# A change to a kernel

A Trainium2 kernel in raw Bass. Each change is traced through the code before it is run; then its result is given, and at the end why.

## The inputs

From the reference program:

~~~python
D_MODEL = 2048
BATCH = 1
SEQ = 256
DEPTH = 1
HEAD_DIM = 128
N_ATT_HEADS = 8
N_KV_GROUPS = 2
HEADS_PER_GROUP = N_ATT_HEADS // N_KV_GROUPS
ATT_WIDTH = N_ATT_HEADS * HEAD_DIM
KV_WIDTH = N_KV_GROUPS * HEAD_DIM
N_CONV_GROUPS = 8
CONV_WIDTH = N_CONV_GROUPS * HEAD_DIM
MIX_WIDTH = ATT_WIDTH + CONV_WIDTH
N_MIX_GROUPS = N_ATT_HEADS + N_CONV_GROUPS
N_BRANCH = 3
CMP_BLOCK = 32
CMP_STRIDE = 16
CMP_HIDDEN = 512
SLC_BLOCK = 64
N_SELECT = 16
WINDOW = 512
Q_BLOCK = 128
CONV_K = 3
PEER_HEADS = 8
N_KEYS = 128
N_EXPERTS = N_KEYS * N_KEYS
PEER_QDIM = 256
PEER_HALF = PEER_QDIM // 2
PEER_TOPK = 16
TOKEN_CHUNK = 128
ALPHA = (2.0 * DEPTH) ** 0.25
BETA = (8.0 * DEPTH) ** -0.25
LN_EPS = 1e-5
RMS_EPS = 1e-6
NEG_INF = -1e30
FORCE_BONUS = 1e4
SPLIT_SIZES = (ATT_WIDTH, KV_WIDTH, KV_WIDTH, KV_WIDTH, KV_WIDTH, KV_WIDTH, KV_WIDTH,
               N_ATT_HEADS * N_BRANCH, CONV_WIDTH, CONV_WIDTH, CONV_WIDTH)
IN_WIDTH = sum(SPLIT_SIZES)
def setup_inputs(seed: int = 0) -> dict:
    key = jax.random.key(seed)
    ks = jax.random.split(key, 24)
    L, D = DEPTH, D_MODEL
    nrm = lambda k, shape, sc: jax.random.normal(k, shape, jnp.float32) * sc
    col_scale = np.concatenate([
        np.ones(ATT_WIDTH), np.ones(KV_WIDTH), np.full(KV_WIDTH, BETA), np.ones(KV_WIDTH),
        np.full(KV_WIDTH, BETA), np.ones(KV_WIDTH), np.full(KV_WIDTH, BETA),
        np.ones(N_ATT_HEADS * N_BRANCH), np.full(CONV_WIDTH, BETA), np.ones(CONV_WIDTH),
        np.ones(CONV_WIDTH)]).astype(np.float32)
    return {
        'x': nrm(ks[0], (BATCH, SEQ, D), 1.0),
        'w_in': nrm(ks[1], (L, D, IN_WIDTH), D ** -0.5) * jnp.asarray(col_scale),
        'cmp_k_pos': nrm(ks[2], (L, CMP_BLOCK, HEAD_DIM), 0.1),
        'cmp_k_w1': nrm(ks[3], (L, CMP_BLOCK * HEAD_DIM, CMP_HIDDEN), (CMP_BLOCK * HEAD_DIM) ** -0.5),
        'cmp_k_b1': nrm(ks[4], (L, CMP_HIDDEN), 0.01),
        'cmp_k_w2': nrm(ks[5], (L, CMP_HIDDEN, HEAD_DIM), CMP_HIDDEN ** -0.5),
        'cmp_v_pos': nrm(ks[6], (L, CMP_BLOCK, HEAD_DIM), 0.1),
        'cmp_v_w1': nrm(ks[7], (L, CMP_BLOCK * HEAD_DIM, CMP_HIDDEN), (CMP_BLOCK * HEAD_DIM) ** -0.5),
        'cmp_v_b1': nrm(ks[8], (L, CMP_HIDDEN), 0.01),
        'cmp_v_w2': nrm(ks[9], (L, CMP_HIDDEN, HEAD_DIM), CMP_HIDDEN ** -0.5),
        'conv_w': nrm(ks[10], (L, CONV_K, CONV_WIDTH), 0.5),
        'head_norm_g': 1.0 + nrm(ks[11], (L, MIX_WIDTH), 0.02),
        'w_out': nrm(ks[12], (L, MIX_WIDTH, D), BETA * MIX_WIDTH ** -0.5),
        'ln1_g': 1.0 + nrm(ks[13], (L, D), 0.02),
        'ln1_b': nrm(ks[14], (L, D), 0.01),
        'w_query': nrm(ks[15], (L, D, PEER_HEADS * PEER_QDIM), D ** -0.5),
        'sub_keys': nrm(ks[16], (L, PEER_HEADS, 2, N_KEYS, PEER_HALF), PEER_HALF ** -0.5),
        'expert_u': nrm(ks[17], (L, N_EXPERTS, D), D ** -0.5),
        'expert_v': nrm(ks[18], (L, N_EXPERTS, D), BETA),
        'ln2_g': 1.0 + nrm(ks[19], (L, D), 0.02),
        'ln2_b': nrm(ks[20], (L, D), 0.01),
    }
def setup_inputs(seed=0):
    import zlib
    import numpy as np
    out = dict(_drawn_inputs(seed))
    spreads = {}
    factors = {'cmp_k_pos': 3.051, 'cmp_k_b1': 31.207, 'cmp_v_b1': 2.96, 'ln2_g': 8.508, 'ln2_b': 16.746}
    for name, (base, spread) in spreads.items():
        noise = np.random.default_rng([zlib.crc32(name.encode()), seed]).standard_normal(out[name].shape)
        drawn = base * np.exp(spread * noise) if base else spread * noise
        out[name] = __import__('jax').numpy.asarray(drawn.astype(out[name].dtype))
    for name, factor in factors.items():
        out[name] = (out[name] * factor).astype(out[name].dtype)
    return out
~~~

## The kernel

This version passes the check below. Parts that the changes do not touch are left out, as marked.

~~~python
import concourse.bass as bass
from concourse import mybir
F32 = mybir.dt.float32
F32R = mybir.dt.float32r
BF16 = mybir.dt.bfloat16
U32 = mybir.dt.uint32
ALU = mybir.AluOpType
ACT = mybir.ActivationFunctionType
AX = mybir.AxisListType
P = 128
D = 2048
SEQ = 256
KC = D // P
# ... lines 14 to 19 left out
GATE0 = KV0 + 6 * 256
U0 = GATE0 + 3 * NH
B0 = U0 + CONV_W
C0 = B0 + CONV_W
NCMP = (SEQ - 32) // 16 + 1
CHID = 512
NKEY = 128
TOPK = 16
NU = 16
RU = 8
RV = 7
AHEAD = 4
EARLY_V = 4
# ... lines 33 to 39 stand in the diff
LEAD = 3
G_TOK = 8
NG_T = P // G_TOK
PICKS = (P, P - 2 * TOPK)
IDS_AT = {(0, 4): 1, (8, 9): 10, (9, 1): 11, (9, 9): 12, (10, 1): 13, (10, 9): 14, (11, 1): 15}
IDS_AT.update({(n, 1): n + 1 for n in range(1, 9)})
HOT0_AT = {180 + 5 * b // 2: b for b in range(NG_T)}
HOT1_AT = {14 * TOPK + 5 + 3 * b // 2: b for b in range(NG_T)}
HTW = SEQ + 2
TCOL = (slice(0, P), slice(P + 2, SEQ + 2))
JOBS = [(0, (0,)), (1, (0,)), (0, (1,)), (1, (1,))] + [(h, (0, 1)) for h in range(2, PH)]
QBANK = (4, 2)
SBANK = (7, 6)
# ... lines 53 to 92 left out
def build(nc, x, w_in, cmp_k_pos, cmp_k_w1, cmp_k_b1, cmp_k_w2, cmp_v_pos, cmp_v_w1, cmp_v_b1, cmp_v_w2,
# ... lines 94 to 103 left out
    def at(name, shape, dt, offset=None):
        n = 2 if dt is BF16 else 4
        for s in shape[1:]:
            n *= s
        if offset is None:
            offset, top[0] = top[0], top[0] + (n + 31) // 32 * 32
        assert offset + n <= nc.sbuf_usable_end, name
        return nc.alloc_sbuf_tensor_at(name, shape, dt, offset=offset)
    K = 1024
# ... lines 113 to 121 left out
    oc = o_ring + 16 * K
    top[0] = oc + 128 * K
    xh = at("xh", [P, 2, D], F32, oc + 16 * K)
    mix_hi = at("mix_hi", [P, KC, SEQ], F32R, oc + 32 * K)
    mix_lo = at("mix_lo", [P, KC, SEQ], F32R, oc + 48 * K)
    pos = [oc + 64 * K]
    def tmp(name, shape, dt=F32):
# ... lines 129 to 133 left out
        assert pos[0] <= oc + 112 * K, name
# ... lines 135 to 164 left out
    assert pos[0] <= oc + 96 * K, pos[0] - oc
    pos[0] = oc + 96 * K
# ... lines 167 to 169 left out
    sq = at("sq", [P, 8, SEQ], F32, oc + 108 * K)
    w1_ring = at("w1_ring", [P, 5, 2, CHID], F32, oc + 108 * K)
    blk = at("blk", [P, 32, 30], F32, o_qT)
    blk_hl = at("blk_hl", [P, 2, 32, 64], F32R, oc + 32 * K)
    hraw = at("hraw", [62, 2, CHID], F32, oc + 48 * K)
    hid = at("hid", [32, 2, CHID], F32, oc + 52 * K)
    hidT = at("hidT", [P, 2, 4, 32], F32, oc + 56 * K)
    w2 = at("w2", [P, 2, 4, HD], F32, oc + 58 * K)
    gw_hl = at("gw_hl", [P, KC, 64], F32R, oc + 48 * K)
    gw = at("gw", [P, KC, 24], F32, oc + 52 * K)
    g_raw = at("g_raw", [56, SEQ], F32, oc + 54 * K)
    hT = at("hT", [P, KC, HTW], F32, o_act)
    mixr = at("mixr", [P, KC, P], F32, o_act + 16 * K + 512)
    skeys = at("skeys", [P, 16, P], F32, oc + 64 * K)
    ln_g = at("ln_g", [P, D], F32, oc + 118 * K)
    ln_b = at("ln_b", [P, D], F32, oc + 56 * K)
    wo_ring = at("wo_ring", [P, 4, 4, 512], F32, o_ring)
    wq_ring = [at(f"wq_ring{i}", [P, 4, 4, 512], F32, (oc + 64 * K, oc + 32 * K)[i]) for i in range(2)]
    scores = at("scores", [P, 16, 2, NKEY], F32, oc + 112 * K)
    rpos = [oc + 104 * K]
    def rtmp(name, shape, dt=F32):
# ... lines 191 to 195 left out
        assert rpos[0] <= oc + 112 * K, name
# ... lines 197 to 210 left out
    eid = at("eid", [P, NU, TOPK], U32, o_lo)
    b_val = at("b_val", [P, NU, TOPK], F32, o_lo + 1 * K)
    b_id = at("b_id", [P, 2, NU, TOPK], F32, o_lo + 2 * K)
    u_dot = at("u_dot", [P, NU, TOPK], F32, o_lo + 4 * K)
    gate = at("gate", [P, NU, TOPK], F32, o_lo + 5 * K)
    n_max = at("n_max", [P, NU], F32, o_lo + 6 * K)
    g_sum = at("g_sum", [P, NU], F32, o_lo + 6 * K + 64)
    g_inv = at("g_inv", [P, NU], F32, o_lo + 6 * K + 128)
    l2st = at("l2st", [P, 2, 4, 6], F32, o_lo + 6 * K + 192)
    l2mv = at("l2mv", [P, 2, 2], F32, o_lo + 6 * K + 384)
# ... lines 221 to 225 left out
    pickT = at("pickT", [P, 2, 3, P], F32, o_lo + 6 * K + 512)
    hot1 = at("hot1", [P, 2, G_TOK, FD], F32, o_lo + 9 * K + 512)
    hot2 = at("hot2", [P, 2, G_TOK, NKEY], F32, o_act + 8 * K)
    dense0 = at("dense0", [P, FD, P], F32, oc + 96 * K)
    dense1 = [at("dense1a", [P, FA, P], F32, oc + 116 * K), at("dense1b", [P, FD - FA, P], F32, oc + 16 * K)]
    y0 = at("y0", [P, D], F32, oc + 96 * K)
    skT = at("skT", [P, 16, P], F32, oc + 96 * K)
    o_u = o_act + 16 * K + 512
    u_home = [o_u + 16 * K, o_u + 24 * K] + [o_ring + 8 * K * i for i in range(4)] + [o_u, o_u + 8 * K]
    v_home = [oc + 64 * K + 8 * K * i for i in range(4)] + [oc + 32 * K, oc + 40 * K, o_act]
    u_slot = [at(f"u_slot{i}", [P, D], F32, u_home[i]) for i in range(RU)]
    v_slot = [at(f"v_slot{i}", [P, D], F32, v_home[i]) for i in range(RV)]
# ... lines 238 to 244 stand in the diff
    iota_row = at("iota_row", [P, FD], F32)
    iota16 = iota_key[:, 0:16]
    eps = at("eps", [P, 2], F32)
    warm = at("warm", [P, 1], F32)
    lnst = at("lnst", [P, 2, 4, 6], F32)
    lnmv = at("lnmv", [P, 2, 2], F32)
    lnrs = at("lnrs", [P, 2], F32)
    st2 = at("st2", [P, 2, 2], F32)
    params = at("params", [P, 136], F32)
    lncol = params[:, 104:136]
    psum_all = nc.alloc_psum_tensor("psum_all", [P, 8, 512], F32)
    bank = [psum_all[:, i, :] for i in range(8)]
    names = """s_ident s_const s_small s_cw2 s_skeys s_lnrow s_ln2row s_out
        tr_done tr_hi tr_lo params_T params_ok s_gw gw_hi_ok gw_ready gate_mm graw_ok gateT_mm gsum_ok gate_sig gates_ok
        blk_raw blk_hi_ok blk_ready hid_mm hraw_ok hsum_mm hid_ready hidT_mm hidT_ok cmp_mm cmp_ok
        hi_done lo_done slot_used acc_act acc_dve
        qk_done biased exps probs_ready pt_done pt_act pt_dve o_done y_att
        squared y_conv norm_mm rms_ok mixf_ready mix_hi_ok mix_ready
# ... lines 263 to 269 stand in the diff
    s_wh = [nc.alloc_semaphore(f"s_wh{i}") for i in range(4)]
    s_w1 = [nc.alloc_semaphore(f"s_w1_{i}") for i in range(5)]
    s_wa = [nc.alloc_semaphore(f"s_wa{i}") for i in range(4)]
    s_wb = [nc.alloc_semaphore(f"s_wb{i}") for i in range(4)]
    s_u = [nc.alloc_semaphore(f"s_u{i}") for i in range(RU)]
    s_v = [nc.alloc_semaphore(f"s_v{i}") for i in range(RV)]
    s_d = [nc.alloc_semaphore(f"s_d{i}") for i in range(RD)]
    def bview(i, *shape):
        n = 1
        for s in shape:
            n *= s
        names_ = "abc"[:len(shape)]
        if len(shape) == 1:
# ... lines 283 to 294 left out
        before = [m for m in range(n) if JOBS[m][0] % 2 == JOBS[n][0] % 2]
# ... lines 296 to 306 left out
    def _(sp):
        def load_x(q):
            sp.dma_start(xh[:, :, 512 * q:512 * q + 512], x_v[:, :, 512 * q:512 * q + 512]).then_inc(s_x[q], 16)
        def load_tile(n):
            t, hh = divmod(n, 2)
            g, kind = (t - 2) // 10, kind_of(t)
            rows = slice(8 * hh, 8 * hh + 8)
            if n >= 4:
                sp.wait_ge(S["lo_done"], chunk_end(n - 4))
            if kind in "KV":
                for b in range(2):
                    sp.dma_start(w_ring[:, n % 4, :, 128 * b:128 * b + 128], kv_v["KV".index(kind), g, b][:, rows, :]
# ... lines 319 to 321 left out
            for m in range(2):
                sp.dma_start(w_ring[:, n % 4, 4 * m:4 * m + 4, :], win_v[:, 8 * hh + 4 * m:8 * hh + 4 * m + 4, col:col + 256]
                             ).then_inc(s_w[n % 4], 16)
        for n in range(2):
            for m in range(2):
                load_x(2 * n + m)
                sp.dma_start(w_ring[:, n, 4 * m:4 * m + 4, :], win_v[:, 8 * n + 4 * m:8 * n + 4 * m + 4, KV0:KV0 + 256]
# ... lines 329 to 331 left out
        def load_wq(j, q):
            for n in range(2):
                sp.dma_start(wq_ring[j % 2][:, q, 2 * n:2 * n + 2, :],
                             wq_v[:, 4 * q + 2 * n:4 * q + 2 * n + 2, 512 * j:512 * j + 512]
                             ).then_inc((s_wa, s_wb)[j % 2][q], 16)
        for j in range(4):
            for r in range(4):
                sp.wait_ge(S["lo_done"], chunk_end(2 * TILES + 4 * j + r - 4))
                k = KORD[j][4 * r]
                for m in range(2):
                    sp.dma_start(wo_ring[:, r, 2 * m:2 * m + 2, :],
                                 wout_v[:, k + 2 * m:k + 2 * m + 2, 512 * j:512 * j + 512]).then_inc(s_w[r], 16)
                if j == 2:
                    sp.wait_ge(S["sk_mm"], 4)
                    sp.wait_ge(S["y_conv"], 4)
                    sp.wait_ge(S["norm_mm"], 8)
                    load_wq(0, r)
        sp.wait_ge(S["slot_used"], N_ITEMS)
        sp.dma_start(ln_b[:, :], ln1_b.partition_broadcast(P).rearrange("p a d -> p (a d)")).then_inc(S["s_lnb"], 16)
        for q in range(3):
            load_wq(1, q)
        sp.wait_ge(S["h1_ok"], 1)
        load_wq(1, 3)
        for j in range(2, 4):
            for q in range(4):
                sp.wait_ge(S["wq_used"], 4 * (j - 2) + q + 1)
                load_wq(j, q)
        for f in range(FD):
            if f < RD:
                sp.wait_ge(S["dots_done"], TOPK * NU - RU + f + 1)
            else:
# ... lines 363 to 368 stand in the diff
        sp.wait_ge(S["final_ok"], 1)
        sp.dma_start(out_v[:, 0, :], y0[:, :]).then_inc(S["s_out"], 16)
        for q in range(4):
            sp.wait_ge(S["final_ok"], q + 2)
            sp.dma_start(out_v[:, 1, 512 * q:512 * q + 512], xh[:, 1, 512 * q:512 * q + 512]).then_inc(S["s_out"], 16)
        sp.wait_ge(S["s_out"], 16 * 5)
    @block.gpsimd
    def _(pool):
        nc.gpsimd.memset(ident[:, :], 0.0)
        pool.drain()
        nc.gpsimd.affine_select(out=ident[:, :], in_=ident[:, :], compare_op=ALU.not_equal, fill=1.0,
                                base=0, pattern=[[-1, P]], channel_multiplier=1).then_inc(S["s_ident"], 1)
# ... lines 381 to 406 left out
        nc.gpsimd.iota(iota_row[:, :], [[1, FD]], base=NKEY - FD, channel_multiplier=0, **kw)
# ... lines 408 to 411 left out
        nc.gpsimd.tensor_scalar(distc[:, :, :], distc[:, :, :], -15.5, None, ALU.add)
# ... lines 413 to 443 left out
        def gather_u(n, k):
# ... lines 445 to 451 left out
            if m >= RU:
                pool.wait_ge(S["dots_done"], m - RU + 1)
            nc.gpsimd.indirect_dma_start(out=u_slot[m % RU][:, :], out_offset=None, in_=expert_u[0],
                                         in_offset=bass.IndirectOffsetOnAxis(ap=eid[:, n, k:k + 1], axis=0)
                                         ).then_inc(s_u[m % RU], 16)
        def gather_v(n, k):
            m = TOPK * n + k
            if m == 0:
                pool.wait_ge(S["wq_used"], 12)
            if m == EARLY_V:
                pool.wait_ge(S["wq_used"], 16)
            if RV <= m < PE_PICKS + RV:
# ... lines 464 to 469 stand in the diff
                                             bounds_check=ROWS - 1, oob_is_err=False).then_inc(s_v[m % RV], 16)
            else:
                nc.gpsimd.indirect_dma_start(out=v_slot[m % RV][:, :], out_offset=None, in_=expert_v[0], in_offset=src
                                             ).then_inc(s_v[m % RV], 16)
        for m in range(TOPK * AHEAD):
            gather_u(m // TOPK, m % TOPK)
            if m == TOPK * AHEAD - 9:
                for k in range(EARLY_V):
                    gather_v(0, k)
        sent = TOPK * AHEAD
        for m in range(EARLY_V, TOPK * NU):
            while sent < min(TOPK * NU, TOPK * AHEAD + (m + 1) * 13 // 10):
                gather_u(sent // TOPK, sent % TOPK)
                sent += 1
            if m == PE_PICKS:
                while sent < TOPK * NU:
# ... lines 486 to 489 left out
    def _(pe):
# ... lines 491 to 511 left out
        def transpose_unit(u):
# ... lines 513 to 516 left out
            for kk in range(2):
                for t in range(2):
                    col = 128 * (2 * u + kk)
                    ins = nc.tensor.transpose(bank[4 + u % 4][:, 256 * kk + 128 * t:256 * kk + 128 * t + 128],
                                              xh[:, t, col:col + 128], ident[:, :])
            ins.then_inc(S["tr_done"], 1)
        def c_slot(q):
            n = C(q)
            kv, j = divmod(q, 32)
# ... lines 526 to 536 left out
        def hid_sum(kv):
            pe.wait_ge(S["hraw_ok"], kv + 1)
            nc.tensor.matmul(bank[(2, 4)[kv]][0:30, :], ident[0:62, 32:62], hraw[0:62, kv, :], start=False, stop=True,
                             skip_group_check=True).then_inc(S["hsum_mm"], 1)
        def hid_transposes():
            pe.wait_ge(S["hid_ready"], 2)
            for kv in range(2):
                for m in range(4):
                    o = bank[5][:, 128 * kv + 32 * m:128 * kv + 32 * m + 30]
                    ins = nc.tensor.transpose(o, hid[0:30, kv, 128 * m:128 * m + 128], ident[0:30, 0:30])
# ... lines 547 to 565 left out
        def gate_transposes():
            pe.wait_ge(S["graw_ok"], 1)
            for t in range(2):
                ins = nc.tensor.transpose(bank[7][:, 64 * t:64 * t + 56], g_raw[0:56, 128 * t:128 * t + 128], ident[0:56, 0:56])
# ... lines 570 to 588 left out
        def transpose_probs(g, r):
            pe.wait_ge(S["probs_ready"], R * g + r + 1)
            for b in range(2):
                for c in range(2):
                    nc.tensor.transpose(bank[4][:, 256 * b + 128 * c:256 * b + 128 * c + 128],
                                        sc1[:, b, 128 * c:128 * c + 128], ident[:, :])
            for b in range(2):
                nc.tensor.transpose(bank[5][:, 128 * b:128 * b + 128], sc0[:, b, :], ident[:, :])
            for t in range(2):
                ins = nc.tensor.transpose(bank[5][0:16, 256 + 128 * t:384 + 128 * t], scc[:, t, :], ident[:, :])
# ... lines 599 to 633 left out
        def transpose_row(t, k0, k1, b):
            for k in range(k0, k1):
                ins = nc.tensor.transpose(bank[b][:, 128 * (k - k0):128 * (k - k0) + 128],
                                          xh[:, t, 128 * k:128 * k + 128], ident[:, :])
            ins.then_inc(S["yt_mm"], 1)
        def query_mm(n, c, k):
            h, ts = JOBS[n]
            j = h // 2
            cols = slice(0 if 0 in ts else P + 2, SEQ + 2 if 1 in ts else P + 2)
            if k % 4 == 0:
                pe.wait_ge((s_wa, s_wb)[j % 2][k // 4], 32 * (j // 2 + 1))
            ins = nc.tensor.matmul(bank[QBANK[h % 2] + c][:, cols],
                                   wq_ring[j % 2][:, k // 4, k % 4, 256 * (h % 2) + 128 * c:256 * (h % 2) + 128 * c + 128],
                                   hT[:, k, cols], start=(k == 0), stop=(k == KC - 1), skip_group_check=True)
# ... lines 648 to 682 left out
        nc.tensor.transpose(bank[2][:, 0:104], prow[0:104, :], ident[0:104, 0:104])
        nc.tensor.transpose(bank[2][:, 104:136], lnrow[0:32, :], ident[0:32, 0:32]).then_inc(S["params_T"], 1)
# ... lines 685 to 720 left out
        for j in range(4):
# ... lines 722 to 732 left out
            for i in range(KC):
# ... lines 734 to 739 left out
                if j == 1 and i < 4:
                    for a in range(4):
                        ins = nc.tensor.transpose(bank[2 + i][:, 128 * a:128 * a + 128], skeys[:, 4 * i + a, :], ident[:, :])
# ... lines 743 to 775 left out
        def transpose_stats(t, b):
            pe.wait_ge(S["std_ok"], t + 1)
            pe.wait_ge(S["mean_ok"], t + 1)
            nc.tensor.transpose(bank[b][0:2, 0:P], st2[:, t, :], ident[:, :]).then_inc(S["st_mm"], 1)
# ... lines 780 to 806 left out
        def pick_transposes(t):
            pe.wait_ge(S["coef_ok"], (PH, NU - 2)[t])
            n = PICKS[t]
            units = slice(PH * t, PH * t + n // TOPK)
            for i, src in enumerate((b_id[:, 0, units, :], b_id[:, 1, units, :], b_val[:, units, :])):
                ins = nc.tensor.transpose(bank[2 + t][0:n, P * i:P * i + P], src.rearrange("p n k -> p (n k)"), ident[:, :])
            ins.then_inc(S["pick_mm"], 1)
        def dense_rows(t, b):
            g, n = NG_T * t + b, PICKS[t]
            pe.wait_ge(S["hot_ok"], g + 1)
            if g >= 2:
                pe.wait_ge(S["dense_ok"], g - 1)
            for i in range(G_TOK):
                ins = nc.tensor.matmul(bank[4 * t + g % 2][:, FD * i:FD * i + FD], hot2[0:n, g % 2, i, :], hot1[0:n, g % 2, i, :],
                                       start=True, stop=True, skip_group_check=True)
            ins.then_inc(S["dense_mm"], 1)
        def dense_mm(t, f):
# ... lines 824 to 831 stand in the diff
        for m in range(PE_PICKS):
            n, k = divmod(m, TOPK)
            if k == 0:
                pe.wait_ge(S["diag_ok"], n + 1)
            if m == 80:
                pick_transposes(0)
            if m % 2 and 93 <= m < 93 + 2 * NG_T:
                dense_rows(0, (m - 93) // 2)
            if m == V0_PICKS:
                for q in range(4):
                    ins = nc.tensor.matmul(bank[4 + q][:, :], ident_a[:, :], xh[:, 0, 512 * q:512 * q + 512],
                                           start=False, stop=True)
                ins.then_inc(S["t0_part"], 1)
                pe.wait_ge(S["dense_ok"], NG_T)
                pe.wait_ge(S["pick_ok"], 2)
            if m == V0_PICKS - 2:
                pick_transposes(1)
            if m >= V0_PICKS + 4:
                if m == V0_PICKS + 4:
                    pe.wait_ge(S["part_ok"], 1)
                dense_rows(1, m - V0_PICKS - 4)
            pe.wait_ge(s_v[m % RV], 16 * (m // RV + 1))
            for q in range(4):
                ins = nc.tensor.matmul(bank[(4 if n < PH else 0) + q][:, :], diag[:, n % 2, k, :],
                                       v_slot[m % RV][:, 512 * q:512 * q + 512], start=(m in (0, V0_PICKS)), stop=False)
            ins.then_inc(S["v_used"], 1)
        for b in range(TOPK - 4, NG_T):
            dense_rows(1, b)
        pe.wait_ge(S["dense_ok"], 2 * NG_T)
        for q in range(4):
            nc.tensor.matmul(bank[4 + q][:, :], ident[:, :], sum0[:, 512 * q:512 * q + 512], start=True, stop=False)
        for f in range(FD + LEAD):
            if f < FD:
                pe.wait_ge(s_d[f % RD], 16 * (f // RD + 1))
# ... lines 866 to 871 stand in the diff
        def hi_to(end):
            while at_item[0] < end:
                n = at_item[0]
                key = ORDER[n]
                if key[0] == "C":
                    if key[1] % 2 == 0:
                        act.wait_ge(s_w1[key[1] // 2 % 5], 16 * (key[1] // 10 + 1))
                elif key[0] == "T" and n < 8:
                    if n % 2 == 0:
                        act.wait_ge(s_wh[n // 2], 16)
                elif key[2] % 4 == 0:
                    m = 2 * key[1] + key[2] // 4 if key[0] == "T" else 2 * TILES + 4 * key[1] + key[2] // 4
                    act.wait_ge(s_w[m % 4], 32 * chunk_loads(m))
                if n >= RING:
                    act.wait_ge(S["slot_used"], n - RING + 1)
                nc.scalar.activation(w_hi[:, n % RING, :], raw_item(n), ACT.Copy).then_inc(S["hi_done"], 1)
                at_item[0] += 1
        def transpose_hi(u):
            act.wait_ge(S["tr_done"], u + 1)
            nc.scalar.activation(act_hi[:, 2 * u:2 * u + 2, :], bview(4 + u % 4, 2, SEQ), ACT.Copy
                                 ).then_inc(S["tr_hi"], 1)
        def tile_out(t, dst, src, scale=1.0):
            act.wait_ge(S["slot_used"], done(t))
            nc.scalar.activation(dst, src, ACT.Copy, scale=scale).then_inc(S["acc_act"], 1)
# ... lines 896 to 908 left out
        def block_hi(kv):
            act.wait_ge(S["blk_raw"], kv + 1)
            nc.scalar.activation(blk_hl[:, kv, :, 0:30], blk[:, :, :], ACT.Copy).then_inc(S["blk_hi_ok"], 1)
        def hidden_raw(kv):
            act.wait_ge(S["hid_mm"], kv + 1)
            nc.scalar.activation(hraw[0:62, kv, :], bank[(2, 4)[kv]][0:62, :], ACT.Copy).then_inc(S["hraw_ok"], 1)
# ... lines 915 to 933 left out
        def probs_out(g, r):
            act.wait_ge(S["pt_done"], R * g + r + 1)
            nc.scalar.activation(pT1[:, :, :, :].rearrange("p b c t -> p (b c t)"), bank[4][:, :], ACT.Copy
                                 ).then_inc(S["pt_act"], 1)
        def att_out(g, r):
# ... lines 939 to 941 left out
            nc.scalar.activation(y_sb[:, r, :], bank[6][:, 0:SEQ], ACT.Copy).then_inc(S["y_att"], 1)
# ... lines 943 to 952 left out
        def inverse_rms(n):
            nc.scalar.activation(sq[:, 2 * n:2 * n + 2, :], sq[:, 2 * n:2 * n + 2, :], ACT.Exp, scale=-0.5
# ... lines 955 to 958 left out
        def mix_att(g):
            act.wait_ge(S["mixf_ready"], (1, 2)[g])
            nc.scalar.activation(mix_hi[:, R * g:R * g + R, :], y_sb[:, 0:4, :], ACT.Copy).then_inc(S["mix_hi_ok"], 1)
        def mix_conv(g, b0, b1, count):
            act.wait_ge(S["mixf_ready"], count)
            nc.scalar.activation(mix_hi[:, NH + R * g + b0:NH + R * g + b1, :], y_sb[:, 4 + b0:4 + b1, :], ACT.Copy
# ... lines 965 to 973 left out
        nc.scalar.activation(gw_hl[:, :, 0:24], gw[:, :, :], ACT.Copy).then_inc(S["gw_hi_ok"], 1)
        hi_to(20)
        block_hi(1)
        for t in range(2, TILES):
            for c in range(8):
# ... lines 979 to 981 left out
                if (t, c) == (3, 7):
                    act.wait_ge(S["gate_mm"], 1)
                    nc.scalar.activation(g_raw[0:56, :], bank[3][0:56, 0:SEQ], ACT.Copy).then_inc(S["graw_ok"], 1)
# ... lines 985 to 1062 left out
        for n in range(4):
            hi_to(O(1, 4 + n))
            act.wait_ge(S["sk_mm"], n + 1)
            nc.scalar.activation(skT[:, 4 * n:4 * n + 4, :].rearrange("p a n -> p (a n)"), bank[2 + n][:, :],
                                 ACT.Copy).then_inc(S["sk_ok"], 1)
        hi_to(N_ITEMS)
        nc.scalar.activation(ident_a[:, :], ident[:, :], ACT.Copy, scale=ALPHA)
        table_of(ACT.Sqrt)
        def row_out(t, k0, k1, b, ready):
            act.wait_ge(S["yt_mm"], ready)
            for k in range(k0, k1):
                ins = nc.scalar.activation(hT[:, k, TCOL[t]], bank[b][:, 128 * (k - k0):128 * (k - k0) + 128], ACT.Copy,
                                           scale=lncol[:, k:k + 1])
# ... lines 1076 to 1079 left out
        def stats_out(t, b):
            act.wait_ge(S["st_mm"], t + 1)
            nc.scalar.activation(stT[0:2, t, :], bank[b][0:2, 0:P], ACT.Copy).then_inc(S["stT_ok"], 1)
        def query_out(n):
            h, ts = JOBS[n]
            b = h % 2
            cols = slice(0 if 0 in ts else P + 2, SEQ + 2 if 1 in ts else P + 2)
            sem, count = query_done(n)
            act.wait_ge(S[sem], count)
            nc.scalar.activation(qp[:, b, :, cols], psum_all[:, QBANK[b]:QBANK[b] + 2, cols], ACT.Copy
                                 ).then_inc(S["qp_ok"], 1)
        def gb_out(n):
            b = JOBS[n][0] % 2
            act.wait_ge(S["gb_mm"], gb_count(n))
            nc.scalar.activation(gb[0:2, b, :].rearrange("p (c n) -> p c n", c=2),
                                 psum_all[0:2, QBANK[b]:QBANK[b] + 2, 384:512], ACT.Copy).then_inc(S["gb_ok"], 1)
        def score_out(n):
# ... lines 1097 to 1100 left out
            nc.scalar.activation(scores[:, 2 * h + ts[0]:2 * h + ts[-1] + 1, :, :],
                                 bview(SBANK[h % 2], 2, 2, NKEY)[:, ts[0]:ts[-1] + 1, :, :], ACT.Copy
# ... lines 1103 to 1109 left out
        def expo_gate(n):
            act.wait_ge(S["ids_ok"], n + 2)
            nc.scalar.activation(b_val[:, n, :], b_val[:, n, :], ACT.Exp, bias=n_max[:, n:n + 1],
                                 scale=lnrs[:, n // PH:n // PH + 1], accum_out=g_sum[:, n:n + 1]).then_inc(S["exp_ok"], 1)
        def gelu_unit(n):
            act.wait_ge(S["dots_done"], TOPK * (n + 1))
            nc.scalar.activation(u_dot[:, n, :], u_dot[:, n, :], ACT.Gelu_apprx_tanh).then_inc(S["gelu_ok"], 1)
        def diagonals(n):
            act.wait_ge(S["coef_ok"], n + 1)
            if n >= 2:
                act.wait_ge(S["v_used"], TOPK * (n - 1))
            for k in range(TOPK):
                ins = nc.scalar.activation(diag[:, n % 2, k, :], ident[:, :], ACT.Copy, scale=gate[:, n, k:k + 1])
            ins.then_inc(S["diag_ok"], 1)
        def root(t):
            act.wait_ge(S["var2_ok"], t + 1)
            nc.scalar.activation(l2rs[:, t:t + 1], l2mv[:, t, 1:2], ACT.Sqrt, bias=eps2[:, 0:1]
# ... lines 1127 to 1142 left out
        def picks_out(t):
            act.wait_ge(S["pick_mm"], t + 1)
            n = PICKS[t]
            nc.scalar.activation(pickT[0:n, t, :, :].rearrange("p a t -> p (a t)"), bank[2 + t][0:n, 0:3 * P], ACT.Copy
                                 ).then_inc(S["pick_ok"], 1)
        def dense_out(t, b):
            g = NG_T * t + b
            act.wait_ge(S["dense_mm"], g + 1)
            cols = slice(G_TOK * b, G_TOK * b + G_TOK)
            src = bview(4 * t + g % 2, G_TOK, FD).rearrange("p t f -> p f t")
            if t == 0:
                nc.scalar.activation(dense0[:, :, cols], src, ACT.Copy
                                     ).then_inc(S["dense_ok"], 1)
            else:
                nc.scalar.activation(dense1[0][:, :, cols], src[:, 0:FA, :], ACT.Copy)
                nc.scalar.activation(dense1[1][:, :, cols], src[:, FA:FD, :], ACT.Copy
                                     ).then_inc(S["dense_ok"], 1)
# ... lines 1160 to 1185 left out
                diagonals(8)
            dense_out(0, b)
        unit(13)
        picks_out(1)
        act.wait_ge(S["t0_part"], 1)
        for q in range(4):
            ins = nc.scalar.activation(sum0[:, 512 * q:512 * q + 512], bank[4 + q][:, :], ACT.Copy)
        ins.then_inc(S["part_ok"], 1)
        expo_gate(14)
        expo_gate(15)
        for b in range(NG_T):
            if b == 8:
# ... lines 1198 to 1203 stand in the diff
    def _(dve):
        V = nc.vector
        at_item = [0]
        def lo_to(end):
            while at_item[0] < end:
                n = at_item[0]
                dve.wait_ge(S["hi_done"], n + 1)
                V.tensor_tensor(w_lo[:, n % RING, :], raw_item(n), w_hi[:, n % RING, :].bitcast(F32), ALU.subtract
                                ).then_inc(S["lo_done"], 1)
                at_item[0] += 1
        def transpose_lo(u):
            dve.wait_ge(S["tr_hi"], u + 1)
            V.tensor_tensor(act_lo[:, 2 * u:2 * u + 2, :], bview(4 + u % 4, 2, SEQ),
                            act_hi[:, 2 * u:2 * u + 2, :].bitcast(F32), ALU.subtract).then_inc(S["tr_lo"], 1)
        def blocks(kv):
            dve.wait_ge(S["slot_used"], done(kv))
            for g in range(NG):
                for hh in range(2):
                    src = bank[kv][:, 256 * g + 16 * hh:256 * g + 16 * hh + 240].rearrange("p (n s) -> p s n", s=16)
                    add = params[:, 40 + 32 * kv + 16 * hh:56 + 32 * kv + 16 * hh].unsqueeze(2).to_broadcast([P, 16, NCMP])
                    V.tensor_tensor(blk[:, 16 * hh:16 * hh + 16, 15 * g:15 * g + 15], src, add, ALU.add)
            dve.drain().then_inc(S["blk_raw"], 1)
            dve.drain().then_inc(S["acc_dve"], 1)
        def blocks_lo(kv):
            dve.wait_ge(S["blk_hi_ok"], kv + 1)
            V.tensor_tensor(blk_hl[:, kv, :, 32:62], blk[:, :, :], blk_hl[:, kv, :, 0:30].bitcast(F32), ALU.subtract
                            ).then_inc(S["blk_ready"], 1)
            dve.drain()
        def bias(g, r):
            dve.wait_ge(S["qk_done"], R * g + r + 1)
            sl = nslope[:, R * g + r:R * g + r + 1]
            V.scalar_tensor_tensor(sc1[:, :, :], dist1[:, :].unsqueeze(1).to_broadcast([P, 2, 256]), sl,
                                   bview(2, 2, 256), ALU.mult, ALU.add)
            V.scalar_tensor_tensor(sc0[:, :, :], dist0[:, :].unsqueeze(1).to_broadcast([P, 2, 128]), sl,
                                   bview(3, 2, 128), ALU.mult, ALU.add)
            V.scalar_tensor_tensor(scc[:, :, 0:NCMP], distc[:, :, 0:NCMP], sl,
                                   bank[3][:, 256:288].rearrange("p (t n) -> p t n", t=2)[:, :, 0:NCMP],
                                   ALU.mult, ALU.add)
# ... lines 1242 to 1246 left out
            V.tensor_scalar(nmx[:, :], mx[:, :], -1.0, None, ALU.mult).then_inc(S["biased"], 1)
        def scale(g, r):
            dve.wait_ge(S["exps"], R * g + r + 1)
            V.reciprocal(rg[:, :], sums[:, :])
            V.tensor_tensor(scc[:, :, 0:NCMP], scc[:, :, 0:NCMP], validc[:, :, 0:NCMP], ALU.mult)
            dve.drain()
            V.tensor_tensor(rg[:, :], rg[:, :], gates[:, R * g + r, :], ALU.mult)
            dve.drain()
            V.tensor_tensor(sc1[:, :, :], sc1[:, :, :], rg[:, 0:2].unsqueeze(2).to_broadcast([P, 2, 256]), ALU.mult)
            V.tensor_tensor(sc0[:, :, :], sc0[:, :, :], rg[:, 2:4].unsqueeze(2).to_broadcast([P, 2, 128]), ALU.mult)
            V.tensor_tensor(scc[:, :, 0:NCMP], scc[:, :, 0:NCMP],
                            rg[:, 4:6].unsqueeze(2).to_broadcast([P, 2, NCMP]), ALU.mult
# ... lines 1259 to 1264 left out
        def conv_in(t):
            dve.wait_ge(S["slot_used"], done(t))
            dve.wait_ge(S["acc_act"], evicted(t - 1)[1])
            V.tensor_tensor(cu[:, :, 2:SEQ + 2], bview(t % 2, 2, SEQ), c_sb[:, :, :], ALU.mult
                            ).then_inc(S["acc_dve"], 1)
            dve.drain()
        def conv_tap(t, tap):
            g, pair = (t - 2) // 10, (t - 2) % 10 // 8
            for b in range(2):
                w = params[:, 8 * tap + R * g + 2 * pair + b:8 * tap + R * g + 2 * pair + b + 1]
                if tap == 0:
                    V.tensor_scalar(cv[:, b, :], cu[:, b, 0:SEQ], w, None, ALU.mult)
                else:
                    V.scalar_tensor_tensor(cv[:, b, :], cu[:, b, tap:tap + SEQ], w, cv[:, b, :], ALU.mult, ALU.add)
            dve.drain()
        def conv_out(t):
            pair = (t - 2) % 10 // 9
            dve.wait_ge(S["slot_used"], done(t))
            V.tensor_tensor(y_sb[:, 4 + 2 * pair:6 + 2 * pair, :], bview(t % 2, 2, SEQ), cv[:, :, :], ALU.mult)
            dve.drain().then_inc(S["acc_dve"], 1)
            dve.drain().then_inc(S["y_conv"], 1)
        def normed(g, n, count):
            dve.wait_ge(S["rms_ok"], count)
            for b in range(2 * n, 2 * n + 2):
                col = 24 + NH * (b // 4) + R * g + b % 4
                V.scalar_tensor_tensor(y_sb[:, b, :], y_sb[:, b, :], params[:, col:col + 1], sq[:, b, :],
                                       ALU.mult, ALU.mult)
        def lo_att(g, count):
            dve.wait_ge(S["mix_hi_ok"], count)
            V.tensor_tensor(mix_lo[:, R * g:R * g + R, :], y_sb[:, 0:4, :], mix_hi[:, R * g:R * g + R, :].bitcast(F32),
                            ALU.subtract)
        def lo_conv(g, b0, b1, count):
            dve.wait_ge(S["mix_hi_ok"], count)
            c = NH + R * g
            V.tensor_tensor(mix_lo[:, c + b0:c + b1, :], y_sb[:, 4 + b0:4 + b1, :], mix_hi[:, c + b0:c + b1, :].bitcast(F32),
                            ALU.subtract)
        def out_rows(j):
            acc = (6, 0)[j % 2]
            dve.wait_ge(S["slot_used"], O(j, KC - 1) + 1)
            for b in range(2):
                cols = xh[:, b, 512 * j:512 * j + 512]
                ins = V.scalar_tensor_tensor(cols, cols, ALPHA, bank[acc + b][:, :], ALU.mult, ALU.add)
            ins.then_inc(S["acc_dve"], 1)
            dve.drain()
            for b in range(2):
                V.bn_stats(lnst[:, b, j, :], xh[:, b, 512 * j:512 * j + 512])
# ... lines 1311 to 1324 left out
        V.tensor_tensor(gw_hl[:, :, 32:56], gw[:, :, :], gw_hl[:, :, 0:24].bitcast(F32), ALU.subtract
# ... lines 1326 to 1329 left out
        for t in range(2, TILES):
            for c in range(8):
# ... lines 1332 to 1341 left out
                if (t, c) == (4, 6):
# ... lines 1343 to 1345 left out
                    V.tensor_tensor(gsig[:, :, :], gsig[:, :, :], bview(7, 2, 64)[:, :, 32:56], ALU.add
# ... lines 1347 to 1361 left out
                for g in range(NG):
# ... lines 1363 to 1365 left out
                    if 0 <= r < R and c == 4:
                        scale(g, r)
# ... lines 1368 to 1404 left out
        def row_t0(j):
            dve.wait_ge(S["yt_mm"], j + 1)
            V.tensor_tensor(hT[:, 4 * j:4 * j + 4, TCOL[0]], bview((2, 3, 2)[j], 4, P),
                            lncol[:, 4 * j:4 * j + 4].unsqueeze(2).to_broadcast([P, 4, P]), ALU.mult
                            ).then_inc(S["hT_dve"], 1)
        def mix_raw(k0, k1):
            V.tensor_tensor(mixr[:, k0:k1, :], mix_hi[:, k0:k1, P:SEQ].bitcast(F32), mix_lo[:, k0:k1, P:SEQ].bitcast(F32),
                            ALU.add)
# ... lines 1413 to 1431 left out
        def last_row(t):
            cols = xh[:, t, 1536:2048]
            V.scalar_tensor_tensor(cols, cols, ALPHA, bank[t][:, :], ALU.mult, ALU.add).then_inc(S["row3_ok"], 1)
            dve.drain()
            V.bn_stats(lnst[:, t, 3, :], cols)
        def mean_of(t):
# ... lines 1438 to 1440 left out
            V.tensor_scalar(st2[:, t, 0:1], lnmv[:, t, 0:1], -1.0, None, ALU.mult).then_inc(S["mean_ok"], 1)
# ... lines 1442 to 1445 left out
        def token_major(t, half):
            if half == 0:
                V.scalar_tensor_tensor(xh[:, t, :], xh[:, t, :], lnmv[:, t, 0:1], ln_g[:, :], ALU.subtract, ALU.mult)
            else:
                V.scalar_tensor_tensor(xh[:, t, :], xh[:, t, :], lnrs[:, t:t + 1], ln_b[:, :], ALU.mult, ALU.add)
# ... lines 1451 to 1454 left out
        V.tensor_tensor(hT[:, 14:16, TCOL[0]], bview(2, 2, P), lncol[:, 14:16].unsqueeze(2).to_broadcast([P, 2, P]), ALU.mult
# ... lines 1456 to 1460 left out
        def first_ids():
# ... lines 1462 to 1468 left out
            V.tensor_tensor(cand2[:, 0:4, :].rearrange("p a (h b) -> p (a h) b", h=2),
                            t_val[:, 0, 0:8].unsqueeze(2).to_broadcast([P, 8, 8]),
                            t_val[:, 1, 0:8].unsqueeze(1).to_broadcast([P, 8, 8]), ALU.add)
# ... lines 1472 to 1488 left out
            for a in range(2):
                V.tensor_tensor(eq[:, a, 0:8, 0:8], eq[:, a, 0:8, 0:8],
                                t_idf[:, a, 0:8].unsqueeze(1).to_broadcast([P, 8, 8]), ALU.mult)
            dve.drain()
            for a in range(2):
                V.tensor_reduce(b_id[:, a, 0, 0:8], eq[:, a, 0:8, 0:8], AX.X, ALU.add)
            dve.drain()
            V.scalar_tensor_tensor(eid[:, 0, 0:8], b_id[:, 0, 0, 0:8], float(NKEY), b_id[:, 1, 0, 0:8], ALU.mult, ALU.add
                                   ).then_inc(S["ids_ok"], 1)
        def ids(n):
            t, h = divmod(n, PH)
            if 1 <= n < PH:
# ... lines 1501 to 1514 left out
            V.tensor_tensor(cand[:, :, :], t_val[:, 0, :].unsqueeze(2).to_broadcast([P, 16, 16]),
                            t_val[:, 1, :].unsqueeze(1).to_broadcast([P, 16, 16]), ALU.add)
# ... lines 1517 to 1524 left out
            V.tensor_scalar(n_max[:, n:n + 1], best[:, 0:1], lnrs[:, t:t + 1], -1.0, ALU.mult, ALU.mult)
# ... lines 1526 to 1539 left out
            for a in range(2):
                V.tensor_tensor(eq[:, a, :, :], eq[:, a, :, :],
                                t_idf[:, a, :].unsqueeze(1).to_broadcast([P, TOPK, 16]), ALU.mult)
            dve.drain()
            V.tensor_reduce(b_id[:, :, n, :], eq[:, :, :, :], AX.X, ALU.add)
            dve.drain()
            new = slice(0 if n else 8, TOPK)
            V.scalar_tensor_tensor(eid[:, n, new], b_id[:, 0, n, new], float(NKEY), b_id[:, 1, n, new], ALU.mult, ALU.add
                                   ).then_inc(S["ids_ok"], 1)
        def dot(n, k):
            m = TOPK * n + k
            dve.wait_ge(s_u[m % RU], 16 * (m // RU + 1))
            V.scalar_tensor_tensor(u_slot[m % RU][:, :], u_slot[m % RU][:, :], 1.0, xh[:, n // PH, :], ALU.mult, ALU.mult,
                                   accum_out=u_dot[:, n, k:k + 1]).then_inc(S["dots_done"], 1)
        def gates_of(n):
# ... lines 1555 to 1558 left out
            V.scalar_tensor_tensor(b_val[:, n, :], u_dot[:, n, :], g_inv[:, n:n + 1], b_val[:, n, :], ALU.mult, ALU.mult)
            dve.drain()
            V.scalar_tensor_tensor(gate[:, n, :], b_id[:, 0, n, :], float(NKEY - FD) if n < NU - 2 else float(NKEY),
                                   b_val[:, n, :], ALU.is_lt, ALU.mult).then_inc(S["coef_ok"], 1)
        def hot_rows(t, b):
            g, n = NG_T * t + b, PICKS[t]
            cols = slice(G_TOK * b, G_TOK * b + G_TOK)
            if b == 0:
                dve.wait_ge(S["pick_ok"], t + 1)
            if g >= 2:
                dve.wait_ge(S["dense_mm"], g - 1)
            row, key, coef = (pickT[0:n, t, i, cols].unsqueeze(2) for i in range(3))
            V.tensor_tensor(hot1[0:n, g % 2, :, :], iota_row[0:n, :].unsqueeze(1).to_broadcast([n, G_TOK, FD]),
                            row.to_broadcast([n, G_TOK, FD]), ALU.is_equal)
            V.tensor_tensor(hot2[0:n, g % 2, :, :], iota_key[0:n, :].unsqueeze(1).to_broadcast([n, G_TOK, NKEY]),
                            key.to_broadcast([n, G_TOK, NKEY]), ALU.is_equal)
            dve.drain()
            V.tensor_tensor(hot1[0:n, g % 2, :, :], hot1[0:n, g % 2, :, :], coef.to_broadcast([n, G_TOK, FD]), ALU.mult
                            ).then_inc(S["hot_ok"], 1)
        def add_row(m):
            n, k = divmod(m, TOPK)
# ... lines 1580 to 1585 stand in the diff
            dve.drain().then_inc(S["var2_ok"], 1)
        def root_inverse(t):
            dve.wait_ge(S["std2_ok"], t + 1)
            V.reciprocal(l2rs[:, t:t + 1], l2rs[:, t:t + 1])
            dve.drain()
        V.memset(eps2[:, :], LN_EPS).then_inc(S["eps2_ok"], 1)
        first_ids()
        dve.wait_ge(S["s_lnb"], 16)
        token_major(0, 1)
        ids(0)
        for n in range(NU):
            for k in range(TOPK):
                dot(n, k)
# ... lines 1599 to 1610 left out
                if n and k == (10 if n < NU - 2 else 2):
# ... lines 1612 to 1619 left out
        V.tensor_scalar(xh[:, 1, :], xh[:, 1, :], ALPHA, None, ALU.mult)
        dve.drain()
        for m in range(PE_PICKS, TOPK * NU):
            if m == PE_PICKS + TOPK:
                gates_of(NU - 1)
            if m == TOPK * NU - 10:
                for q in range(4):
                    dve.wait_ge(S["t0_sum"], q + 1)
                    V.bn_stats(l2st[:, 0, q, :], bank[4 + q][:, :])
                stats_of(0)
            if m == TOPK * NU - 8:
                dve.wait_ge(S["s_ln2row"], 32)
                root_inverse(0)
                V.scalar_tensor_tensor(y0[:, :], psum_all[:, 4:8, :].rearrange("p a b -> p (a b)"), l2mv[:, 0, 0:1],
                                       ln2g_sb[:, :], ALU.subtract, ALU.mult)
                dve.drain()
# ... lines 1636 to 1652 stand in the diff
    block_cm.__exit__(None, None, None)
_INS = ['x', 'w_in', 'cmp_k_pos', 'cmp_k_w1', 'cmp_k_b1', 'cmp_k_w2', 'cmp_v_pos', 'cmp_v_w1', 'cmp_v_b1',
        'cmp_v_w2', 'conv_w', 'head_norm_g', 'w_out', 'ln1_g', 'ln1_b', 'w_query', 'sub_keys', 'expert_u',
        'expert_v', 'ln2_g', 'ln2_b']
def kernel(**inputs):
    import numpy as _np
    import concourse.bacc as _bacc
    from concourse import mybir as _mybir
    from concourse.bass_utils import run_bass_kernel_spmd as _run
    nc = _bacc.Bacc("TRN2", target_bir_lowering=False, num_devices=1)
    arrays, args = {}, []
    for name in _INS:
        a = _np.ascontiguousarray(inputs[name])
        arrays[f"in_{name}_dram"] = a
        args.append(nc.dram_tensor(f"in_{name}_dram", a.shape, _mybir.dt.from_np(a.dtype), kind="ExternalInput").ap())
    out = nc.dram_tensor("out_0_dram", (1, SEQ, D), _mybir.dt.float32, kind="ExternalOutput").ap()
# ... lines 1669 to 1671 left out
~~~

## The check

Each version is built for the chip and then run in the instruction-level simulator with its race detector on. The run must end, and the outputs must be finite and agree with the reference within bounds. A version can fail by a data race, a semaphore race, a deadlock, NaN or inf, wrong values, a read of memory that it has not written, or a refusal by the build. The simulator fills memory that was never written with NaN and refuses most reads of bytes that still belong to an earlier tile.

## Change 1, to the kernel above

~~~diff
--- before.py
+++ after.py
@@ -33,7 +33,9 @@
 PH = 8
 V0_PICKS = TOPK * PH
 PE_PICKS = V0_PICKS + TOPK
-RD = 8
+RD = 7
+SPLIT = TOPK * NU - 12
+HALF = D // 2
 FD = 40
 FA = 24
 ROWS = (NKEY - FD) * NKEY
@@ -238,7 +240,7 @@
     diag = at("diag", [P, 2, TOPK, P], F32, oc + 48 * K)
     sum0 = at("sum0", [P, D], F32, oc + 56 * K)
     ln2g_sb = at("ln2g_sb", [P, D], F32, oc + 48 * K)
-    ln2b_sb = at("ln2b_sb", [P, D], F32, oc + 56 * K)
+    ln2b_sb = at("ln2b_sb", [P, D], F32, u_home[7])
     ident = at("ident", [P, P], F32)
     ident_a = at("ident_a", [P, P], F32)
     iota_key = at("iota_key", [P, NKEY], F32)
@@ -263,7 +265,7 @@
         row3_ok var_ok std_ok mean_ok st_mm stT_ok yt_mm hT_act hT_dve h1_ok t1_mm s_lnb
         sk_mm sk_ok wq_used q_mm qp_ok gb_mm gb_ok score_mm score_ok
         ids_ok exp_ok dots_done gelu_ok coef_ok diag_ok v_used v_dve eps2_ok var2_ok std2_ok
-        t0_part part_ok pick_mm pick_ok hot_ok dense_mm dense_ok dense_used t0_sum t1_sum final_ok""".split()
+        t0_part part_ok v_left pick_mm pick_ok hot_ok dense_mm dense_ok dense_used t0_sum t1_sum t1_left final_ok""".split()
     S = {n: nc.alloc_semaphore(n) for n in names}
     s_w = [nc.alloc_semaphore(f"s_w{i}") for i in range(4)]
     s_x = [nc.alloc_semaphore(f"s_x{i}") for i in range(4)]
@@ -363,6 +365,7 @@
                 sp.wait_ge(S["dense_used"], f - RD + 1)
             first = ROWS + NKEY * f
             sp.dma_start(u_slot[f % RD][:, :], expert_v[0][first:first + NKEY, :]).then_inc(s_d[f % RD], 16)
+        sp.wait_ge(S["dots_done"], TOPK * NU)
         for row, src in ((ln2g_sb, ln2_g), (ln2b_sb, ln2_b)):
             sp.dma_start(row[:, :], src.partition_broadcast(P).rearrange("p a d -> p (a d)")
                          ).then_inc(S["s_ln2row"], 16)
@@ -464,6 +467,8 @@
                 pool.wait_ge(S["v_used"], m - RV + 1)
             if m >= PE_PICKS + RV:
                 pool.wait_ge(S["v_dve"], m - RV - PE_PICKS + 1)
+                if m - RV >= SPLIT:
+                    pool.wait_ge(S["v_left"], m - RV - SPLIT + 1)
             src = bass.IndirectOffsetOnAxis(ap=eid[:, n, k:k + 1], axis=0)
             if n < NU - 2:
                 nc.gpsimd.indirect_dma_start(out=v_slot[m % RV][:, :], out_offset=None, in_=expert_v[0], in_offset=src,
@@ -824,8 +829,8 @@
             src = dense0[:, f, :] if t == 0 else dense1[f >= FA][:, f - FA * (f >= FA), :]
             for q in range(4):
                 ins = nc.tensor.matmul(bank[(4 if t == 0 else 0) + q][:, :], src, u_slot[f % RD][:, 512 * q:512 * q + 512],
-                                       start=False, stop=(f == FD - 1))
-                if f == FD - 1:
+                                       start=False, stop=(f == FD - 1 and (t == 0 or q >= 2)))
+                if f == FD - 1 and (t == 0 or q >= 2):
                     ins.then_inc(S[("t0_sum", "t1_sum")[t]], 1)
             if t and f < FD - RD:
                 ins.then_inc(S["dense_used"], 1)
@@ -866,6 +871,19 @@
                 dense_mm(0, f)
             if f >= LEAD:
                 dense_mm(1, f - LEAD)
+        pe.wait_ge(S["v_dve"], SPLIT - PE_PICKS)
+        for q in range(2):
+            nc.tensor.matmul(bank[q][:, :], ident[:, :], xh[:, 1, 512 * q:512 * q + 512], start=False, stop=False)
+        pe.wait_ge(S["diag_ok"], NU)
+        for m in range(SPLIT, TOPK * NU):
+            pe.wait_ge(s_v[m % RV], 16 * (m // RV + 1))
+            for q in range(2):
+                ins = nc.tensor.matmul(bank[q][:, :], diag[:, 1, m % TOPK, :], v_slot[m % RV][:, 512 * q:512 * q + 512],
+                                       start=False, stop=(m == TOPK * NU - 1))
+                if m == TOPK * NU - 1:
+                    ins.then_inc(S["t1_left"], 1)
+            if m < TOPK * NU - 1:
+                ins.then_inc(S["v_left"], 1)
     @block.scalar
     def _(act):
         at_item = [0]
@@ -1198,6 +1216,11 @@
                 gelu_unit(14)
             dense_out(1, b)
         gelu_unit(15)
+        act.wait_ge(S["coef_ok"], NU)
+        act.wait_ge(S["dense_used"], 1)
+        for k in range(SPLIT % TOPK, TOPK):
+            ins = nc.scalar.activation(diag[:, 1, k, :], ident[:, :], ACT.Copy, scale=gate[:, NU - 1, k:k + 1])
+        ins.then_inc(S["diag_ok"], NU - PH - 1)
         for t in range(2):
             root(t)
     @block.vector
@@ -1580,6 +1603,12 @@
             dve.wait_ge(s_v[m % RV], 16 * (m // RV + 1))
             V.scalar_tensor_tensor(xh[:, 1, :], v_slot[m % RV][:, :], gate[:, n, k:k + 1], xh[:, 1, :], ALU.mult, ALU.add)
             dve.drain().then_inc(S["v_dve"], 1)
+        def add_right(m):
+            n, k = divmod(m, TOPK)
+            dve.wait_ge(s_v[m % RV], 16 * (m // RV + 1))
+            V.scalar_tensor_tensor(xh[:, 1, HALF:D], v_slot[m % RV][:, HALF:D], gate[:, n, k:k + 1], xh[:, 1, HALF:D],
+                                   ALU.mult, ALU.add)
+            dve.drain().then_inc(S["v_dve"], 1)
         def stats_of(t):
             dve.drain()
             V.bn_aggr(l2mv[:, t, :], l2st[:, t, :, :])
@@ -1636,17 +1665,23 @@
                 V.scalar_tensor_tensor(y0[:, :], y0[:, :], l2rs[:, 0:1], ln2b_sb[:, :], ALU.mult, ALU.add
                                        ).then_inc(S["final_ok"], 1)
             if m == TOPK * NU - 3:
-                dve.wait_ge(S["t1_sum"], 4)
-                V.tensor_tensor(xh[:, 1, :], xh[:, 1, :], psum_all[:, 0:4, :].rearrange("p a b -> p (a b)"), ALU.add)
+                dve.wait_ge(S["t1_sum"], 2)
+                V.tensor_tensor(xh[:, 1, HALF:D], xh[:, 1, HALF:D], psum_all[:, 2:4, :].rearrange("p a b -> p (a b)"), ALU.add)
                 dve.drain()
-            add_row(m)
-        for q in range(4):
-            V.bn_stats(l2st[:, 1, q, :], xh[:, 1, 512 * q:512 * q + 512])
+            if m < SPLIT:
+                add_row(m)
+            else:
+                add_right(m)
+        for q in (2, 3, 0, 1):
+            if q < 2:
+                dve.wait_ge(S["t1_left"], q + 1)
+            V.bn_stats(l2st[:, 1, q, :], xh[:, 1, 512 * q:512 * q + 512] if q >= 2 else bank[q][:, :])
         stats_of(1)
         root_inverse(1)
         for q in range(4):
             cols = slice(512 * q, 512 * q + 512)
-            V.scalar_tensor_tensor(xh[:, 1, cols], xh[:, 1, cols], l2mv[:, 1, 0:1], ln2g_sb[:, cols], ALU.subtract, ALU.mult)
+            V.scalar_tensor_tensor(xh[:, 1, cols], xh[:, 1, cols] if q >= 2 else bank[q][:, :], l2mv[:, 1, 0:1],
+                                   ln2g_sb[:, cols], ALU.subtract, ALU.mult)
             dve.drain()
             V.scalar_tensor_tensor(xh[:, 1, cols], xh[:, 1, cols], l2rs[:, 1:2], ln2b_sb[:, cols], ALU.mult, ALU.add
                                    ).then_inc(S["final_ok"], 1)
~~~

### Trace

1. The hunks, in order.
 - Constants: `RD` 8→7, `SPLIT` = 256-12 = 244, `HALF` = 1024.
 - `ln2b_sb` moves from oc+56K to `u_home[7]` = o_u+8K.
 - New semaphores `v_left` and `t1_left`.
 - SP waits `dots_done` 256 before the two ln2 row loads.
 - Pool adds a `v_left` wait for v gathers with m-RV >= 244.
 - `dense_mm`: for t=1, stop and `t1_sum` stay only on q=2,3.
 - PE tail: banks 0,1 receive xh columns 0:1024, then picks 244..255 through `diag[:, 1]`.
 - ACT builds `diag[:, 1, 4:16]` and adds 7 to `diag_ok`.
 - DVE gains `add_right`; the t=1 sum, statistics and normalization split at column 1024, with q=0,1 read from PSUM.

2. Dense ring with seven slots. The load of f < 7 waits `dots_done` 249+f; the last gather into slot f is m=248+f, whose dot raises the count to 249+f. Later loads wait `dense_used` f-6: f=7 needs 1, f=20 needs 14, f=39 needs 33. PE increments for t=1 and f < 33, so 33 increments exist. The load of f needs tile f-7 consumed for t=1, which happens in loop trip f-4, before trip f waits for it. `s_d` has 7 entries and the PE wait uses the same `f // RD`. The smaller ring neither starves nor overwrites.

3. Does the new home of `ln2b_sb` still hold live data? It spans o_act+24.5K to o_act+32.5K, exactly `u_slot[7]`. The dense ring now uses slots 0..6, so slot 7 has gathers only, m=255 last. `sp.wait_ge(S["dots_done"], TOPK * NU)` covers that gather and the dot that writes the slot in place. `hot2` ends at o_act+16K and `v_home[6]` at o_act+8K. DVE waits `s_ln2row` 32 at m=248 before using either row. The declarations at 221-225 are left out, but the range belonged to `u_slot[7]` already.

4. `ln2g_sb` shares oc+48K..56K with `diag[:, 0]`. Its last user is n=8, picks 128..143, on PE before the dense loop. SP has passed `dense_used` 33, which comes later on PE; matmuls complete in order. The new diagonals lie in half 1, at 56K + 4*512 B = oc+58K up to 64K, so they do not touch ln2g.

5. Half 1 is also `sum0`. Can ACT overwrite it before PE reads it? PE reads `sum0` in four ident matmuls before the dense loop. ACT has `act.wait_ge(S["dense_used"], 1)`, raised by t=1, f=0 afterwards. The Trainium skill's TensorE page states that matmuls start and complete in program order, so the read is finished. With ln2b at its old home this rewrite would clash; it has been moved.

6. `diag_ok` count: `diagonals` covers n=0..8, which gives 9 as PE_PICKS=144 demands. The new increment is 16-8-1 = 7, total 16, and PE waits for NU=16. One last instruction carries it, after twelve in-order activations. The increment of 7 is unusual: the Trainium skill's quick reference says compute semaphores go by 1, and no printed line uses 7 on a compute engine. A build refusal is possible here, though the rule reads as a contrast with DMA's 16; a small risk remains.

7. The source `gate[:, 15, 4:16]` is written by `gates_of(15)` at m=160, the sixteenth `coef_ok`. ACT waits 16, after `gelu_unit(15)` that this call needs, so there is no cycle there. `root(0)` now follows the diagonals; DVE asks for `std2_ok` at m=248, later than m=160, while `dense_used` depends on PE and SP work that DVE has already enabled by its dots.

8. PE tail operands. `v_dve` 100 means m=144..243 are added, and each increment sits on a DVE drain. xh columns 0:1024 then hold ALPHA*h plus those picks. From 244 DVE runs `add_right`, columns 1024:2048 only, so PE's read and DVE's writes are disjoint. The ident matmuls have start=False onto banks 0,1 opened at m=128, so written bits are set and the data accumulates. All operands are SBUF fp32 and 512 columns fit one bank.

9. Slot reuse. Gather m=251 waits `v_dve` 101 and `v_left` 1, both for pick 244 in the same slot, 244%7=6=251%7. Gather 255 waits `v_dve` 105 and `v_left` 5, pick 248. PE waits `s_v[6]` at 16*35 for 244; the next increment on that semaphore follows `v_left` 1, hence follows that wait. `v_left` is on q=1, after q=0 has completed. No gather can fill either reader's count early.

10. Can the three queues block each other? DVE at 246 wants `t0_sum`, at 248 the row loads, at 251 gather 251. That gather wants PE pick 244, which wants `v_dve` 100, `diag_ok` 16 and gather 244. Gather 244 waits only for DVE pick 237. At 253 DVE wants `t1_sum` 2, produced at the end of the dense loop, before PE's tail. PE picks 251..255 want gathers that need `v_dve` at most 105, pick 248. Every dependency points backwards, so the chain ends.

11. Banks. At m=253 DVE reads banks 2,3, whose last writes carry the two `t1_sum` increments; PE is on banks 0,1 only. At the end `bn_stats` reads bank 0 after `t1_left` 1, while PE may write bank 1; the Trainium skill's PSUM page counts a collision per bank and quadrant, so these are apart. Bank 1 waits for 2. Each of the two increments is attached to its own q at m=255.

12. Sums. Left: xh through 243, pass-one and dense contributions in banks 0,1, plus picks 244..255 with gates of n=15. Right: xh with banks 2,3 added at 253 and all picks by DVE. Each pick enters once per half. `n < NU - 2` masks gates only below n=14, so n=15 gates are full, matching unbounded gathers.

13. Final writes. DVE reads PSUM as one tensor input beside SBUF `ln2g_sb`, which is legal, and writes xh left columns after `t1_left`, hence after PE's ident read. `stats_of` drains before aggregation, and `l2st` slots 0..3 are all filled despite order 2,3,0,1. SP still stores q after `final_ok` q+2.

14. No fault follows from the printed lines. The riskiest new access is ACT's overwrite of `sum0` by `diag[:, 1, 4:16]`, closed by the `dense_used` wait; next is Pool's reuse of slots still read by PE, closed by `v_left`. The residual doubt is the increment of 7 and unseen lines. The forecast is a pass.

Verdict before the run: it passes the check (chance of passing: 85 in 100).

### Result

The version passed the check. It also gave the right result on a Trainium2 chip.

## Why change 1 passed

A near version failed with a data race:

~~~text
RaceCondition: Single-core race (core 0)
WRITE(ln2b_sb_162) without proper synchronization with prior op WRITE(u_slot7_151) which is DVE instruction #1373, but this WRITE is only synchronized with DVE instructions through #1372. The current op is SDMA packets on HWDGE queue of SP (qSPDynamicHW) engines 0,1,2,3,4,5,6,7,8,9,10,11,12,13,14,15 (#198 on engine 0).
[cut]
~~~

From that version to this one:

~~~diff
--- before.py
+++ after.py
@@ -366,4 +366,5 @@
             first = ROWS + NKEY * f
             sp.dma_start(u_slot[f % RD][:, :], expert_v[0][first:first + NKEY, :]).then_inc(s_d[f % RD], 16)
+        sp.wait_ge(S["dots_done"], TOPK * NU)
         for row, src in ((ln2g_sb, ln2_g), (ln2b_sb, ln2_b)):
             sp.dma_start(row[:, :], src.partition_broadcast(P).rearrange("p a d -> p (a d)")
~~~

The weak spot is the new home of `ln2b_sb`, `u_home[7]`, the bytes of `u_slot[7]`. With `RD = 7` the dense loads use slots 0 to 6. Their waits, `TOPK * NU - RU + f + 1`, end at 255 for f=6. Pick 255 falls in slot 255 % 8 = 7, and its dot writes that slot in place and raises `dots_done` to 256. No dense load asks for 256, and `dense_used` up to 33 says nothing of that dot. Only `sp.wait_ge(S["dots_done"], TOPK * NU)` before the row loads orders it.

The near version lacks just that line. Its message names WRITE(ln2b_sb_162) against WRITE(u_slot7_151), DVE #1373, with the DMA ordered only through #1372: one dot short, as 255 against 256.

The rule comes from the code and the message: a DMA into reused bytes must be ordered after their earlier users, here by waiting for the count raised by their last writer. In the kernel before the change, RD was 8, so the load f=7 itself waited for 256, and `ln2b_sb` lay at oc+56K, away from slot 7.

The bytes of `diag[:, 1]` and `sum0` overlapped before the change too; what is new is that ACT writes `diag[:, 1]` after `sum0` has been filled. That write is held by `act.wait_ge(S["dense_used"], 1)`, raised after PE's reads of `sum0`. Leaving that wait out was not run.

The trace in hindsight. The forecast was right. Step 3 decided it: it placed `ln2b_sb` at o_act+24.5K to o_act+32.5K, found pick 255 to be the last user of slot 7, and closed the reuse with the wait for 256, the very line the near version lacks. Step 2 gave the counts behind it, 249+f and 33. The result settles the doubt of step 6: the increment of 7 on `diag_ok` builds, and the chip gave the right result with it. Step 3 leaned in part on unprinted declarations, a doubt it stated; the clean run agrees with it.

To carry over. When a ring is shortened and its freed slot is given to a new buffer, check that the new writer waits for the last user of exactly that slot, since the waits of the remaining slots may stop one count earlier.
